# Three-branch gated convolution and attention block with output projection and normalisation

A Trainium2 kernel in raw Bass, and a series of changes to it. Each change is traced through the code, then its result is given.

The kernel walks a 2048-row sequence in four chunks of 512 rows, with five engine programs written in raw form and ordered only by semaphores. For each chunk TensorE projects the normalised input through streamed weights split into a high and a low part, computes attention scores and values, and projects the branch outputs; VectorE forms and merges the gated products, and ScalarE and VectorE write the two parts of the merged sum to `mTh` and `mTl`. The output projection runs in `fin_part`: eight weight tiles, four for each 512-column half, accumulate into the four banks of `FIN_BANKS[half]` and count on `fin_done`. VectorE adds each bank to the residual rows in `xres` and counts on `fin_freed`; ScalarE squares the rows (`rsq_done`), GpSimd takes the power, VectorE scales (`row_ready`) and the sync engine stores. The last chunk has its own tail, which treats rows 2 and 3 in two column halves so that less work is left after the final matmul.

## The inputs

The reference program's inputs, by name, type and shape:

~~~text
x: float32 [1, 2048, 1024]
norm_g: float32 [1, 1024]
w_in: float32 [1, 1024, 8704]
gate_b: float32 [1, 3072]
conv_a_w: float32 [1, 31, 512]
conv_a_b: float32 [1, 512]
ln_a_g: float32 [1, 512]
ln_a_b: float32 [1, 512]
w_a_out: float32 [1, 512, 1024]
lam_q1: float32 [1, 64]
lam_k1: float32 [1, 64]
lam_q2: float32 [1, 64]
lam_k2: float32 [1, 64]
subln_g: float32 [1, 128]
w_b_out: float32 [1, 512, 1024]
conv_c_w: float32 [1, 3, 512]
w_c_out: float32 [1, 512, 1024]
w_o: float32 [1, 1024, 1024]
final_g: float32 [1024]
~~~

## The kernel

This version passes the check below. Parts that the changes do not touch are left out, as marked.

~~~python
from contextlib import ExitStack
import concourse.bass as bass
from concourse import mybir
import numpy as np
F32 = mybir.dt.float32
F32R = mybir.dt.float32r
ALU = mybir.AluOpType
ACT = mybir.ActivationFunctionType
AX = mybir.AxisListType
P = 128
D = 1024
SEQ = 2048
CHUNK = 512
NCHUNK = SEQ // CHUNK
NT = CHUNK // P
KT = D // P
H = 4
KB = 4
TAPS_A = 31
TAPS_C = 3
HALO_A = TAPS_A - 1
HALO_C = TAPS_C - 1
HEAD_TILES = 11
Q_, K_, AG, AV, V_, AZ, CC_, BZ, CX, CB, CZ = range(HEAD_TILES)
M_OUT = 8
NORM_EPS = 1e-6
SUBLN_EPS = 1e-5
LAM_INIT = 0.8 - 0.6 * 1.0
MASKED = -(2.0 ** 100)
FLT_MAX = float(np.finfo(np.float32).max)
OMAX = 2.0 ** 64
OSCALE = 2.0 ** -4
QSCALE = 0.125
COL_CW = 0
COL_CB = COL_CW + H * TAPS_A
COL_LG = COL_CB + H
COL_LB = COL_LG + H
COL_CC = COL_LB + H
COL_GB = COL_CC + H * TAPS_C
COL_SG = COL_GB + 3 * M_OUT
COL_NG = COL_SG + 1
COLS = COL_NG + KT
W_SLOTS = 3
W_GA = H * HEAD_TILES
W_MID = W_GA + M_OUT
W_YA = W_MID + 3 * M_OUT
W_FIN = W_YA + M_OUT // 2
WO_T = 8
W_CHUNK = W_FIN + WO_T
PARTS = 6
FIN_SIGNALS = WO_T + 3
SPAN = PARTS * W_CHUNK
END = SPAN * NCHUNK
HEAD_STEPS = PARTS * HEAD_TILES
G_GA = H * HEAD_TILES
G_MID = G_GA + M_OUT
G_YA = G_MID + 4 * M_OUT
G_CHUNK = G_YA + M_OUT
BANK_CHUNK = G_CHUNK // 2
def bank(r):
    return (r + 1) % 2
def bank_use(c, r):
    return BANK_CHUNK * c + r // 2
def head_group(h, idx):
    return HEAD_TILES * h + idx
def gate_group(m, g):
    return G_GA + m if g == 0 else G_MID + 4 * m + g - 1
def y_group(m, g):
    return G_YA + m if g == 0 else G_MID + 4 * m + 1 + g
def weight_slot(c, i):
    return (W_CHUNK * c + i) % W_SLOTS
# ... lines 72 to 78 left out
def units_before(c):
    return sum(16 * (k + 1) for k in range(c))
def unit(c, h, t, j):
    return units_before(c) + (h * NT + t) * (c + 1) + j
def head_at(c, h):
    return H * c + h
def tile_at(c, h, t):
    return 16 * c + 4 * h + t
def score_slot(c, h, t, j):
    return unit(c, h, t, j) % 2
def score_use(c, h, t, j):
    return unit(c, h, t, j) // 2
def width(c, t, j):
    return CHUNK if j < c else (t + 1) * P
def loads_before(c, h, j):
    return H * (c - 1 - j) + h
def pair_at(c, h, q):
    return 2 * (H * c + h) + q
def turns_in(c):
    return 4 * c + 3
def turns_before(c):
    return sum(H * turns_in(k) for k in range(c))
def turned(c, h, q, j, g):
    return turns_before(c) + h * turns_in(c) + q * (2 * c + 1) + 2 * j + g
def turned_blocks(c, q, j, g):
    return [(b, i) for b in (2 * g, 2 * g + 1) for i in range(2) if j < c or b <= 2 * q + i]
def many_at(c, h, t):
    return 16 * (c - 1) + 4 * h + t
def wdiff_at(c, h, t):
    return 16 * (c - 1) + 4 * h + t + 1
SCORE_AT = 17
SCORE_SPAN = 55
MAX_LAG = (1, 1, 1, 1)
EXP_LAG = (2, 2, 2, 2)
MAX_ODD = (-15, -5, -3, -1)
EXP_ODD = (-14, -4, -1, -1)
WDIFF_LAG = (3, 3, 3, 3)
WEXP_LAG = (4, 4, 4, 4)
SUM_LAG = (5, 5, 5, 5)
SCALE_LAG = (6, 6, 4, 6)
COMB_LAG = (8, 7, 7, 7)
TURN_LAG = (12, 11, 10, 10)
TURN_GAP = (8, 6, 4, 3)
HI_LAG = (0, 0, 0, -1)
LO_LAG = (1, 1, 1, 0)
PV_LAG = (4, 4, 4, 4)
OCOPY_LAG = (5, 5, 5, 5)
CLAMP_LAG = (6, 6, 6, 6)
OSQ_LAG = (7, 7, 7, 7)
OSUM_LAG = (10, 10, 10, 9)
OVAR_LAG = (11, 11, 11, 10)
OPOW_LAG = (11, 11, 11, 11)
OSCALE_LAG = (13, 13, 13, 12)
STORE_LAG = (0, 14, 14, 13)
BACK_LAG = (0, 24, 24, 24)
ZB_LAG = (0, 32, 32, 32)
ZBHI_LAG = (0, 33, 33, 33)
ZBLO_LAG = (0, 34, 34, 34)
DIRECT_SPREAD = (19, 15, 15, 15)
DIRECT_ZB = (19, 16, 16, 16)
DIRECT_HI = (20, 17, 17, 17)
DIRECT_LO = (21, 18, 18, 18)
Q_LO_AT = 3
K_LO_AT = 1
Z_AT = 1
VTURN_AT = 42
VHI_AT = 43
VLO_AT = 44
ZCHI_AT = 69
ZCLO_AT = 70
LN_AT = (408, 408, 408, 414)
LN_CENTER_AT = 2
LN_SQ_AT = 3
LN_ADD_AT = 5
LN_VAR_AT = 10
LN_POW_AT = 10
LN_SPREAD_AT = 13
LN_APPLY_AT = 15
LN_TANH_AT = 18
LN_PROD_AT = 21
ZA_HI_AT = 23
ZA_LO_AT = 24
X_LOAD_AT = (436, 440)
XN_AT = (452, 444, 444, 0)
XS_AT = (468, 460, 460, 0)
XT_LOADS = 4
XT_LOAD_AT = (459, 451, 451, 0)
XT_LOAD_STEP = 6
XRES_STEP = 4
XT_AT = (469, 461, 461, 0)
XT_STEP = 5
XT_HI = 1
XT_LO = 2
GATE_END = PARTS * (W_GA + 1)
MID_STEPS = 3 * PARTS
MID_AT = PARTS * W_MID
YA_AT = PARTS * W_YA
FIN_AT = PARTS * W_FIN
def score_step(c, h, t, j):
    return HEAD_STEPS * h + SCORE_AT + (t * (c + 1) + j) * SCORE_SPAN // (4 * (c + 1) - 1)
# ... lines 179 to 185 left out
UNITS = [unit_table(c) for c in range(NCHUNK)]
def units_at(c, p):
    return UNITS[c].get(p, ())
def units_of(c, p, odd):
    return [(h, t, j) for h, t, j in units_at(c, p) if (t * (c + 1) + j) % 2 == odd]
def tiles_at(c, p):
    return [(h, t) for h, t, j in units_at(c, p) if j == c]
# ... lines 193 to 201 left out
TURNED = [turned_table(c) for c in range(NCHUNK)]
def turned_at(c, p):
    return TURNED[c].get(p, ())
def pairs_at(c, p):
    return [(h, q) for h, q, j, g in turned_at(c, p) if j == c and g == q]
SPARE = 14
def direct(c, h, q):
    return c == 0 or (h, q) == (H - 1, 1)
def direct_at(c, p, lag):
    return [u for u in pairs_at(c, p - lag[c]) if direct(c, *u)]
def far_at(c, p, lag):
    return [u for u in pairs_at(c, p - lag[c]) if not direct(c, *u)]
def spreads_before(c, h, q):
    return 2 * h + q if c == 0 else 2 * H + c - 1
def stores_before(c, h, q):
    return (2 * H - 1) * (c - 1) + 2 * h + q
STORES = (2 * H - 1) * (NCHUNK - 1)
# ... lines 219 to 238 left out
HEAD_TAPS = (58, 46, 24, 0)
HEADS_FROM = 40
HEADS_TO = 264
AFTER_FROM = 268
DVE_SPLITS = 44
DVE_SPLIT_AT = 3
OPENING_LAG = 2
OPENING = [(r, k - OPENING_LAG * r) for k in range(KT + OPENING_LAG) for r in range(2)
# ... lines 247 to 260 left out
ROOMS = [room_table(c) for c in range(NCHUNK)]
TAPS = [tap_table(c) for c in range(NCHUNK)]
# ... lines 263 to 276 left out
TURN = turn_table()
LAST_O = [TURN["s", c, H - 1, 1] for c in range(NCHUNK)]
def build(nc, x, x_t, w_stream, cols, final_g, lam_v, out, kd, vd, ws, rs):
    with ExitStack() as ctx:
        def sb(name, shape, dt=F32):
            return ctx.enter_context(nc.sbuf_tensor(name, shape, dt))
        def psum(name, shape):
            return ctx.enter_context(nc.psum_tensor(name, shape, F32))
        def sem(name):
            return ctx.enter_context(nc.semaphore(name))
        hT = sb("hT", [P, 2, KT, CHUNK], F32R)
        KM = sb("KM", [P, 2, SEQ], F32R)
        VM = sb("VM", [P, SEQ // P, 2 * P], F32R)
        mTh = KM[:, :, :].rearrange("p m (k n) -> p (m k) n", n=CHUNK)
        mTl = VM[:, :, :].rearrange("p (m k) n -> p m (k n)", m=M_OUT)
        PX = sb("PX", [P, 2, KB, 2, CHUNK])
        xres = PX[:, 1, :, :, :].rearrange("p t m n -> p t (m n)")
        ZA = sb("ZA", [P, 2, KB, CHUNK], F32R)
        QM = ZA[:, 0, 0:2, :]
        AT = ZA[:, 1, :, :].rearrange("p (u a) n -> p u a n", u=2)
        ZB = sb("ZB", [P, 2, KB, CHUNK], F32R)
        ZC = sb("ZC", [P, 2, KB, CHUNK], F32R)
        Wraw = sb("Wraw", [P, 2, D])
        Wp = sb("Wp", [P, W_SLOTS, 2, D], F32R)
        SZA = sb("SZA", [P, H, CHUNK])
        UC = sb("UC", [P, H, CHUNK])
        UA = sb("UA", [P, H * (HALO_A + CHUNK)])
        U4 = UA[:, :].rearrange("p (h n) -> p h n", h=H)
        AS = UA[:, 0:H * CHUNK].rearrange("p (h n) -> p h n", h=H)
        ffull = UA[:, D:2 * D]
        V2 = sb("V2", [P, HALO_C + CHUNK])
        VT = V2[:, 0:CHUNK]
        ACCS = sb("ACCS", [P, 2, CHUNK])
        ACC, ACC2 = ACCS[:, 0, :], ACCS[:, 1, :]
        junk = ACCS[:, :, :].rearrange("p a n -> p (a n)")
        CT = sb("CT", [P, CHUNK])
        lamt = CT[:, 0:256].rearrange("p (a n) -> p a n", n=64)
        Y = sb("Y", [P, CHUNK])
        TG = sb("TG", [P, 2, CHUNK])
        SZB = sb("SZB", [P, CHUNK])
        LT = [SZB[:, :], Y[:, :], ACC2, VT]
# ... lines 318 to 339 left out
        PJ = [psum(f"PJ{b}", [P, CHUNK]) for b in range(2)]
        SC = [psum(f"SC{b}", [P, 2, CHUNK]) for b in range(2)]
        TB = psum("TB", [P, CHUNK])
        OB = psum("OB", [P, CHUNK])
        FIRST_BANKS = [OB, SC[1][:, 1, :]]
        FIN_BANKS = [[SC[0][:, 0, :], SC[0][:, 1, :], SC[1][:, 0, :], SC[1][:, 1, :]],
# ... lines 346 to 377 left out
            sem("ln_var"), sem("ln_pow"), sem("ln_diag"), sem("ln_bcast"), sem("ln_n"), sem("ln_tanh"))
        zaf_ready, za_hi, za_lo = sem("zaf_ready"), sem("za_hi"), sem("za_lo")
        s_ready, acc_ready, mt_hi, mt_lo = sem("s_ready"), sem("acc_ready"), sem("mt_hi"), sem("mt_lo")
        xsq_done, xvar_ready, xpow_done, x_diag_ready = (
            sem("xsq_done"), sem("xvar_ready"), sem("xpow_done"), sem("x_diag_ready"))
        x_spread_done, h_full, h_hi, h_lo = sem("x_spread_done"), sem("h_full"), sem("h_hi"), sem("h_lo")
        half_square, factor_ready, half_scaled = sem("half_square"), sem("factor_ready"), sem("half_scaled")
        rsq_done, rvar_ready, rpow_done, row_ready = (
            sem("rsq_done"), sem("rvar_ready"), sem("rpow_done"), sem("row_ready"))
        const_pool = sem("const_pool")
        lam_dot, lam_exp = sem("lam_dot"), sem("lam_exp")
        dve_step = sem("dve_step")
        def room(r):
            return PX[:, r // (2 * KB), r // 2 % KB, r % 2, :]
        def probs(c, h, t, j, m):
            return room(ROOMS[c][0][h, t, j, m][0])
        def room_free(eng, done):
            if done is not None:
                eng.wait_ge(comb_done if done[0] == "comb" else t_done, done[1])
        def pair_rooms(c):
            if c > 0:
                return [Wraw[:, 0, k * 2 * P:(k + 1) * 2 * P] for k in range(4)]
            return [room(SPARE + k // 2)[:, k % 2 * 2 * P:(k % 2 + 1) * 2 * P] for k in range(4)]
        OV = Wraw[:, 1, 0:2 * P]
        O2 = OB[:, :].rearrange("p (a n) -> p a n", a=2)
        def gate_a(c, m):
            return room(ROOMS[c][1][m][0])
        def merged(m):
            return PX[:, 1, m % 4, m // 4, :]
        def xrow(t):
            return (SZA if t < 2 else UC)[:, 2 * (t % 2):2 * (t % 2) + 2, :].rearrange("p a n -> p (a n)")
        xdiag = SZB
        def xt(c, k):
            return PX[:, 0, k // 2, k % 2, :] if c == 0 else (SZA if k < 4 else UC)[:, k % 4, :]
        def pj(c, r):
            return FIRST_BANKS[r] if c == 0 and r < 2 else PJ[bank(r)]
        def wait(eng, s, v):
            if v > 0:
                eng.wait_ge(s, v)
        def weight_used(eng, c, i):
            if i < W_FIN:
                eng.wait_ge(group_done, G_CHUNK * c + last_group(i) + 1)
            elif i < W_CHUNK - 1:
                eng.wait_ge(fin_done, FIN_SIGNALS * c + i - W_FIN + 1)
            else:
                eng.wait_ge(fin_done, FIN_SIGNALS * (c + 1))
        block = ctx.enter_context(nc.Block())
        @block.sync
        def _(sp):
            def load_raw(w):
                wait(sp, w_lo, w - 1)
                sp.dma_start(Wraw[:, w % 2, :], w_stream[w, :, :]).then_inc(w_loaded[w % 2], 16)
            def store_split(w):
                k = w % W_SLOTS
                sp.wait_ge(w_lo, w + 1)
                sp.dma_start(ws[w, :, :, :], Wp[:, k, :, :].bitcast(F32)).then_inc(w_stored[k], 16)
            def load_split(c, i):
                k, before = weight_slot(c, i), W_CHUNK * c + i - W_SLOTS
# ... lines 436 to 438 left out
                if c == 1:
                    sp.wait_ge(w_stored[i % W_SLOTS], 16 * (i // W_SLOTS + 1))
                sp.dma_start(Wp[:, k, :, :].bitcast(F32), ws[i, :, :, :]).then_inc(w_back[k], 16)
            def load_x(c, t):
                if t < 2:
                    wait(sp, zaf_ready, H * c)
                else:
                    wait(sp, za_lo, H * c)
                sp.dma_start(xrow(t), x[0, c * CHUNK + t * P:c * CHUNK + (t + 1) * P, :]).then_inc(x_loaded[t], 16)
            def load_xt(c, q):
                n = KT // XT_LOADS
# ... lines 450 to 456 left out
            def load_xres(c, t):
                sp.wait_ge(mt_lo, M_OUT * (c + 1))
                sp.dma_start(xres[:, t, :], x[0, c * CHUNK + t * P:c * CHUNK + (t + 1) * P, :]
                             ).then_inc(xres_loaded[t], 16)
            def load_keys(c, h, j):
                if h == 0:
                    sp.wait_ge(fin_done, FIN_SIGNALS * c)
                    sp.wait_ge(k_stored, 16 * H * c)
                else:
# ... lines 466 to 468 left out
            def load_values(c, h, j):
                if h == 0:
                    sp.wait_ge(fin_done, FIN_SIGNALS * c)
                    sp.wait_ge(v_stored, 16 * H * c)
                else:
# ... lines 474 to 481 left out
            def store_values(c, h):
                sp.wait_ge(tb_free, TURN["v", c, h] + 1)
                sp.dma_start(vd[h, :, NT * c:NT * (c + 1), :],
                             VM[:, NT * c:NT * (c + 1), :].bitcast(F32)).then_inc(v_stored, 16)
            def store_rows(c, t):
                sp.wait_ge(row_ready, NT * c + t + 1)
                sp.dma_start(out[0, c * CHUNK + t * P:c * CHUNK + (t + 1) * P, :], xres[:, t, :]
                             ).then_inc(out_stored, 16)
            for t in range(NT):
                load_x(0, t)
# ... lines 492 to 502 left out
            for c in range(NCHUNK):
                for p in range(SPAN):
# ... lines 505 to 536 left out
                    if p == LN_AT[c] + LN_POW_AT + 1:
                        sp.wait_ge(var_done, c + 1)
                        sp.dma_start(ffull, final_g[0:1, :].to_broadcast([P, D])).then_inc(f_loaded, 16)
                    if c < NCHUNK - 1:
                        if p == X_LOAD_AT[0]:
# ... lines 542 to 546 left out
                        for q in range(XT_LOADS):
                            if p == XT_LOAD_AT[c] + XT_LOAD_STEP * q:
                                load_xt(c + 1, q)
                    for t in range(NT):
                        if p == FIN_AT + 5 + XRES_STEP * t:
                            load_xres(c, t)
            c = NCHUNK - 1
            for t in (0, 1):
                store_rows(c, t)
            for t in (2, 3):
                rows = out[0, c * CHUNK + t * P:c * CHUNK + (t + 1) * P, :]
                sp.wait_ge(half_scaled, t - 1)
                sp.dma_start(rows[:, 0:CHUNK], xres[:, t, 0:CHUNK]).then_inc(out_stored, 16)
                sp.wait_ge(row_ready, NT * c + t + 1)
                sp.dma_start(rows[:, CHUNK:D], xres[:, t, CHUNK:D]).then_inc(out_stored, 16)
            sp.wait_ge(out_stored, 16 * (NT * NCHUNK + 2))
            sp.wait_ge(k_stored, 16 * H * (NCHUNK - 1))
            sp.wait_ge(scale_stored, 16 * STORES)
            sp.wait_ge(v_stored, 16 * H * (NCHUNK - 1))
        @block.tensor
        def _(pe):
            def weight_ready(c, i):
                if c == 0:
                    pe.wait_ge(w_lo, i + 1)
                else:
                    k, w = weight_slot(c, i), W_CHUNK * c + i
                    pe.wait_ge(w_back[k], 16 * (w // W_SLOTS - (W_CHUNK - 1 - k) // W_SLOTS))
            def project(c, r, i, ktiles, rhs, lo, hi, off=0):
                slot = weight_slot(c, i)
                for n in range(lo, hi):
                    k, q = divmod(n, 3)
                    wt = Wp[:, slot, 1 if q == 2 else 0, off + k * P:off + (k + 1) * P]
                    mm = pe.matmul(pj(c, r)[:, :], wt, rhs[:, 1 if q == 1 else 0, k, :],
                                   start=(n == 0), stop=(n == 3 * ktiles - 1))
                if hi == 3 * ktiles:
                    mm.then_inc(group_done, 1)
            def free_bank(c, r):
                if r == 1:
                    wait(pe, fin_freed, 8 * c)
                if c > 0 or r > 3:
                    wait(pe, pj_free[bank(r)], bank_use(c, r))
            def opening_part(p):
                for n in range(4 * p, 4 * p + 4):
# ... lines 590 to 595 left out
                    project(0, r, r, KT, hT, 3 * k + q, 3 * k + q + 1)
            def row_part(c, r, i, part):
                if part == 0:
                    weight_ready(c, i)
                    free_bank(c, r)
                project(c, r, i, KT, hT, 4 * part, 4 * part + 4)
            def y_part(c, m, g, i, part, off):
                r = y_group(m, g)
                if part == 0:
# ... lines 605 to 609 left out
                        pe.wait_ge(zc_lo, H * (c + 1))
                    if m == 0 and g == 0:
                        pe.wait_ge(za_lo, H * (c + 1))
                project(c, r, i, KB, (ZA, ZB, ZC)[g], 4 * part, 4 * part + 4, off)
            def fin_part(c, i, part):
                half, w = i // 4, W_FIN + i
                if c == NCHUNK - 1 and i >= WO_T - 2:
                    last_rows_part(c, i, part)
                    return
                if part == 0:
                    weight_ready(c, w)
                    if half == 0:
                        pe.wait_ge(mt_lo, M_OUT * c + 2 * (i + 1))
                    if i == 0:
                        for k in range(2):
                            pe.wait_ge(sc_free[k], units_before(c + 1) // 2)
                    if i == 4:
                        pe.wait_ge(ln_var, c + 1)
                        pe.wait_ge(pj_free[0], BANK_CHUNK * (c + 1))
                for n in range(4 * part, 4 * part + 4):
                    t, kk, q = n // 6, n // 3 % 2, n % 3
                    k = 2 * (i % 4) + kk
                    if i == 4 and n in (12, 18):
                        pe.wait_ge(fin_freed, 8 * c + t - 1)
                    mm = pe.matmul(FIN_BANKS[half][t], (mTl if q == 1 else mTh)[:, k, t * P:(t + 1) * P],
                                   Wp[:, weight_slot(c, w), 1 if q == 2 else 0, kk * CHUNK:(kk + 1) * CHUNK],
                                   start=(k == 0 and q == 0), stop=(k == KT - 1 and q == 2))
                    if n % PARTS == PARTS - 1 and (i == WO_T - 1 or t == NT - 1):
                        mm.then_inc(fin_done, 1)
            def last_rows_part(c, i, part):
                for n in range(24 * (i - WO_T + 2) + 4 * part, 24 * (i - WO_T + 2) + 4 * part + 4):
                    t, a, kk, q = n // 12, n // 6 % 2, n // 3 % 2, n % 3
                    k, w = KT - 4 + 2 * a + kk, W_FIN + WO_T - 2 + a
                    if n in (0, 6):
                        weight_ready(c, w)
                    mm = pe.matmul(FIN_BANKS[1][t], (mTl if q == 1 else mTh)[:, k, t * P:(t + 1) * P],
                                   Wp[:, weight_slot(c, w), 1 if q == 2 else 0, kk * CHUNK:(kk + 1) * CHUNK],
                                   start=False, stop=(k == KT - 1 and q == 2))
                    if n % 12 == 11:
                        mm.then_inc(fin_done, 1)
            def spread_scales(c):
                if c > 0:
                    pe.wait_ge(tb_free, LAST_O[c - 1] + 1)
                    pe.wait_ge(ln_n, H * c)
                for t in range(NT):
                    pe.wait_ge(x_diag_ready, NT * c + t + 1)
                    mm = pe.matmul(TB[:, t * P:(t + 1) * P], onesf[:, :], xdiag[:, t * P:(t + 1) * P],
                                   start=True, stop=True)
                mm.then_inc(x_spread_done, 1)
            def scores(c, h, t, j):
                pair = [(t, j), divmod(t * (c + 1) + j + 1, c + 1)]
                if t == 0 and j == 0:
                    for r in (head_group(h, K_), head_group(h, Q_)):
                        pe.wait_ge(pj_free[bank(r)], bank_use(c, r) + 1)
                    wait(pe, fin_freed, 8 * c)
                for t, j in pair:
                    if t == 0 and j < c:
                        pe.wait_ge(k_loaded[j], 16 * (loads_before(c, h, j) + 1))
                    wait(pe, sc_free[score_slot(c, h, t, j)], score_use(c, h, t, j))
                for t, j in pair:
                    k, w = score_slot(c, h, t, j), width(c, t, j)
                    for n, (ql, kl) in enumerate(((0, 0), (0, 1), (1, 0))):
                        for m in range(2):
                            rows = slice(64 * m, 64 * m + 64)
                            mm = pe.matmul(SC[k][:, m, 0:w], QM[rows, ql, t * P:(t + 1) * P],
                                           KM[rows, kl, j * CHUNK:j * CHUNK + w], start=(n == 0),
                                           stop=(n == 2))
                    mm.then_inc(qk_done, 1)
            def turn_a(c, h, q, j, g):
                pe.wait_ge(comb_done, unit(c, h, 2 * q + 1, j) + 1)
                wait(pe, tb_free, TURN["u", c, h, q, j, g])
                for n, (b, i) in enumerate(turned_blocks(c, q, j, g)):
                    mm = pe.transpose(TB[:, n * P:(n + 1) * P],
                                      probs(c, h, 2 * q + i, j, 0)[:, b * P:(b + 1) * P], identf[:, :])
                mm.then_inc(t_done, 1)
            def times_v(c, h, q, j, g):
                n = pair_at(c, h, q)
# ... lines 687 to 689 left out
                if first:
                    wait(pe, ob_free, n)
                    if h == 0 and q == 0:
                        wait(pe, fin_freed, 8 * c)
                    if q == 0:
                        pe.wait_ge(tb_free, TURN["v", c, h] + 1)
# ... lines 696 to 705 left out
                pe.matmul(O2[:, 0, d1], lo1, AT[:, u % 2, 0, a1], start=False, stop=False)
                pe.matmul(O2[:, 0, :], lo, AT[:, u % 2, 0, a0], start=False, stop=last).then_inc(pv_done, 1)
            def sum_squares(c, h, q):
                squares = pair_rooms(c)[1]
                pe.wait_ge(osq_done, pair_at(c, h, q) + 1)
                wait(pe, tb_free, TURN["o", c, h, q])
                for i in range(2):
                    mm = pe.matmul(TB[:, i:i + 1], squares[:, i * P:(i + 1) * P], onesf[:, 0:1], start=True, stop=True)
                mm.then_inc(osum_done, 1)
            def spread_o(c, h, q):
                pe.wait_ge(on_ready, pair_at(c, h, q) + 1)
                wait(pe, tb_free, TURN["s", c, h, q])
                for i in range(2):
                    mm = pe.transpose(TB[:, i * P:(i + 1) * P], ost[:, 5, i:i + 1].to_broadcast([P, P]), identf[:, :])
                mm.then_inc(o_spread, 1)
            def turn_values(c, h):
                r = head_group(h, V_)
                pe.wait_ge(pj_free[bank(r)], bank_use(c, r) + 1)
                wait(pe, tb_free, TURN["v", c, h])
                for b in range(NT):
                    mm = pe.transpose(TB[:, b * P:(b + 1) * P], VT[:, b * P:(b + 1) * P], identf[:, :])
                mm.then_inc(v_turned, 1)
            def ln_means(c):
                pe.wait_ge(ln_sum, c + 1)
                pe.wait_ge(tb_free, LAST_O[c] + 1)
                pe.matmul(TB[:, :], onesn[:, :], Y[:, :], start=True, stop=True).then_inc(ln_mean, 1)
            def ln_vars(c):
                pe.wait_ge(ln_sqsum, 3 * (c + 1))
                pe.wait_ge(ob_free, 2 * H * (c + 1))
                for t in range(NT):
                    mm = pe.matmul(OB[:, t:t + 1], AS[:, 0, t * P:(t + 1) * P], onesn[:, 0:1], start=True, stop=True)
                mm.then_inc(var_done, 1)
            def ln_spread(c):
                pe.wait_ge(ln_diag, c + 1)
                pe.wait_ge(ln_d, H * (c + 1))
                pe.matmul(TB[:, :], onesf[:, :], ACC, start=True, stop=True).then_inc(ln_bcast, 1)
            pe.wait_ge(const_pool, 7)
            spread_scales(0)
            for c in range(NCHUNK):
                if c > 0:
                    pe.wait_ge(h_lo, KT * (c + 1))
                for p in range(SPAN):
                    for h in range(H):
# ... lines 749 to 784 left out
        def _(act):
# ... lines 786 to 792 left out
            def x_square(c, t):
                act.wait_ge(x_loaded[t], 16 * (c + 1))
                wait(act, xsq_done, NT * c + t)
                act.activation(junk, xrow(t), ACT.Square, accum_out=xst[:, 0, t:t + 1]).then_inc(xsq_done, 1)
            def x_hi(c, k):
                act.wait_ge(h_full, KT * c + k + 1)
                if k == 0 and c > 0:
                    act.wait_ge(group_done, G_CHUNK * (c - 1) + gate_group(M_OUT - 1, 2) + 1)
                act.activation(hT[:, 0, k, :], xt(c, k), ACT.Copy).then_inc(h_hi, 1)
# ... lines 802 to 861 left out
            def weight_exp(c, h, t):
                act.wait_ge(wdiff_ready, many_at(c, h, t) + 1)
                act.activation(wexp[:, t % 2, 0:c + 1, :], wexp[:, t % 2, 0:c + 1, :], ACT.Exp).then_inc(wexp_done, 1)
# ... lines 865 to 883 left out
            def o_square(c, h, q):
                squares = pair_rooms(c)[1]
                act.wait_ge(o_ready, pair_at(c, h, q) + 1)
                act.activation(squares, squares, ACT.Square, scale=OSCALE).then_inc(osq_done, 1)
            def store_scales(c, h, q):
                act.wait_ge(on_ready, pair_at(c, h, q) + 1)
                act.dma_start(rs[stores_before(c, h, q), :, :].rearrange("i p -> p i"), ost[:, 5, :],
                              allow_slow_non_contiguous=True).then_inc(scale_stored, 16)
# ... lines 892 to 919 left out
            def ln_square(c, h):
                act.wait_ge(ln_d, H * c + h + 1)
                act.activation(AS[:, h, :], UC[:, h, :], ACT.Square).then_inc(ln_sq, 1)
            def ln_tanh_part(c, h):
                act.wait_ge(ln_n, H * c + h + 1)
                if h == 0:
                    act.wait_ge(zc_lo, H * (c + 1))
                    act.wait_ge(zb_lo, 2 * H * (c + 1))
                act.activation(LT[h], UC[:, h, :], ACT.Tanh, scale=0.5).then_inc(ln_tanh, 1)
            def za_hi_part(c, h):
                act.wait_ge(zaf_ready, H * c + h + 1)
                act.activation(ZA[:, 0, h, :], UC[:, h, :], ACT.Copy).then_inc(za_hi, 1)
            def merged_hi(c, m):
                act.wait_ge(acc_ready, M_OUT * c + m + 1)
                if m == 0 and c < NCHUNK - 1:
                    act.wait_ge(k_stored, 16 * H * (c + 1))
                act.activation(mTh[:, m, :], merged(m), ACT.Copy, scale=0.5).then_inc(mt_hi, 1)
            def row_square(c, t):
                act.wait_ge(fin_freed, 8 * c + NT + t + 1)
                wait(act, rsq_done, NT * c + t)
                act.activation(junk, xres[:, t, :], ACT.Square, accum_out=rst[:, 0, t:t + 1]).then_inc(rsq_done, 1)
            for t in range(NT):
                x_square(0, t)
# ... lines 943 to 1006 left out
                            row_square(c - 1, t)
                        if c + 1 < NCHUNK and p == XN_AT[c] + 2 * t:
                            x_square(c + 1, t)
                    k, r = divmod(p - XT_AT[c] - XT_HI, XT_STEP)
                    if c + 1 < NCHUNK and r == 0 and 0 <= k < KT:
                        x_hi(c + 1, k)
            c = NCHUNK - 1
            for t in (2, 3):
                act.wait_ge(fin_freed, 8 * c + NT)
                act.activation(ACCS[:, t - 2, :], xres[:, t, 0:CHUNK], ACT.Square, accum_out=xst[:, 0, t:t + 1]
                               ).then_inc(half_square, 1)
            act.wait_ge(half_square, 2)
            for t in (0, 1):
                row_square(c, t)
            for t in (2, 3):
                act.wait_ge(rsq_done, NT * c + t)
                act.wait_ge(fin_freed, 8 * c + NT + t + 1)
                act.activation(junk[:, CHUNK:D], xres[:, t, CHUNK:D], ACT.Square, accum_out=rst[:, 0, t:t + 1]
                               ).then_inc(rsq_done, 1)
            for t in (2, 3):
                act.wait_ge(factor_ready, t - 1)
                act.activation(xres[:, t, 0:CHUNK], xrow(t)[:, 0:CHUNK], ACT.Copy, scale=rst[:, 5, t:t + 1]
                               ).then_inc(half_scaled, 1)
        @block.gpsimd
        def _(pool):
            def split_lo(w):
                k = w % W_SLOTS
                pool.wait_ge(w_hi, w + 1)
                pool.tensor_tensor(Wp[:, k, 1, :], Wraw[:, w % 2, :], Wp[:, k, 0, :].bitcast(F32),
                                   ALU.subtract).then_inc(w_lo, 1)
            def x_power(c, t):
                pool.wait_ge(xvar_ready, NT * c + t + 1)
                pool.tensor_tensor(xst[:, 4, t:t + 1], xst[:, 2, t:t + 1], nhalf[:, 0:1], ALU.pow).then_inc(xpow_done, 1)
            def row_power(c, t):
                pool.wait_ge(rvar_ready, NT * c + t + 1)
                pool.tensor_tensor(rst[:, 4, t:t + 1], rst[:, 2, t:t + 1], nhalf[:, 0:1], ALU.pow).then_inc(rpow_done, 1)
            def o_power(c, h, q):
                pool.wait_ge(ovar_ready, pair_at(c, h, q) + 1)
                pool.tensor_tensor(ost[:, 4, :], ost[:, 2, :], nhalf[:, 0:2], ALU.pow).then_inc(opow_done, 1)
            def ln_power(c):
                pool.wait_ge(ln_var, c + 1)
                pool.tensor_tensor(lnst[:, 3, :], lnst[:, 1, :], nhalf[:, 0:4], ALU.pow).then_inc(ln_pow, 1)
            def zb_lo_pair(c, h, q):
                k = slice(2 * P * q, 2 * P * (q + 1))
                pool.wait_ge(zb_hi, pair_at(c, h, q) + 1)
                pool.tensor_tensor(ZB[:, 1, h, k], pair_rooms(c)[3], ZB[:, 0, h, k].bitcast(F32), ALU.subtract).then_inc(zb_lo, 1)
            def zc_lo_part(c, h):
                pool.wait_ge(zc_hi, head_at(c, h) + 1)
                pool.tensor_tensor(ZC[:, 1, h, :], CT[:, :], ZC[:, 0, h, :].bitcast(F32),
                                   ALU.subtract).then_inc(zc_lo, 1)
            def za_lo_part(c, h):
                pool.wait_ge(za_hi, H * c + h + 1)
                pool.tensor_tensor(ZA[:, 1, h, :], UC[:, h, :], ZA[:, 0, h, :].bitcast(F32),
                                   ALU.subtract).then_inc(za_lo, 1)
            pool.memset(identf[:, :], 0.0).then_inc(const_pool, 1)
            pool.memset(onesf[:, :], 1.0).then_inc(const_pool, 1)
# ... lines 1063 to 1100 left out
        def _(dve):
            steps = {"n": 0}
            tap_done = {}
            def step(ins):
                ins.then_inc(dve_step, 1)
                steps["n"] += 1
                dve.wait_ge(dve_step, steps["n"])
            def clamp(st, t, ready):
                step(dve.tensor_scalar(st[:, 1, t:t + 1], st[:, 0, t:t + 1], 1.0 / D, NORM_EPS, ALU.mult, ALU.add))
                dve.tensor_scalar(st[:, 3, t:t + 1], st[:, 1, t:t + 1], FLT_MAX, None, ALU.is_le)
                dve.tensor_scalar(st[:, 2, t:t + 1], st[:, 1, t:t + 1], FLT_MAX, None, ALU.min).then_inc(ready, 1)
            def split_lo(w):
                k = w % W_SLOTS
                dve.wait_ge(w_hi, w + 1)
                wait(dve, w_lo, w)
                dve.tensor_tensor(Wp[:, k, 1, :], Wraw[:, w % 2, :], Wp[:, k, 0, :].bitcast(F32),
                                  ALU.subtract).then_inc(w_lo, 1)
            def x_clamp(c, t):
                dve.wait_ge(xsq_done, NT * c + t + 1)
                clamp(xst, t, xvar_ready)
# ... lines 1121 to 1136 left out
            def x_lo(c, k):
                dve.wait_ge(h_full, KT * c + k + 1)
                dve.wait_ge(h_hi, KT * c + k + 1)
                dve.tensor_tensor(hT[:, 1, k, :], xt(c, k), hT[:, 0, k, :].bitcast(F32),
                                  ALU.subtract).then_inc(h_lo, 1)
# ... lines 1142 to 1150 left out
            def weight_diff(c, h, t):
                J = c + 1
# ... lines 1153 to 1158 left out
            def scale_factors(c, h, t):
                J = c + 1
# ... lines 1161 to 1242 left out
            def tile(c, h, idx):
# ... lines 1244 to 1287 left out
                elif idx == CZ:
                    dve.scalar_tensor_tensor(out=CT[:, :], in0=TG[:, 0, :], scalar=1.0, in1=src[:, :],
                                             op0=ALU.add, op1=ALU.mult).then_inc(pj_free[b], 1)
                    dve.wait_ge(pj_free[b], use + 1)
                    dve.scalar_tensor_tensor(out=CT[:, :], in0=Y[:, :], scalar=0.5, in1=CT[:, :],
                                             op0=ALU.mult, op1=ALU.mult).then_inc(zcf_ready, 1)
            def conv_tap(c, h, k):
# ... lines 1295 to 1309 left out
                if k == TAPS_A - 1:
                    dve.wait_ge(dve_step, tap_done[k])
                    dve.tensor_tensor(UC[:, h, :], ACC, ACC2, ALU.add).then_inc(conv_done, 1)
                    if h >= 2:
                        sum_heads(c, h)
# ... lines 1315 to 1329 left out
            def ln_add_square(c, h):
                dve.wait_ge(ln_sq, H * c + h + 1)
                wait(dve, ln_sqsum, 3 * c + h - 1)
                dve.tensor_tensor(AS[:, 0, :], AS[:, 0, :], AS[:, h, :], ALU.add).then_inc(ln_sqsum, 1)
            def ln_clamp(c):
                dve.wait_ge(var_done, c + 1)
                step(dve.tensor_scalar(lnst[:, 0, :], OB[:, 0:NT], NORM_EPS, None, ALU.add))
                dve.tensor_scalar(lnst[:, 2, :], lnst[:, 0, :], FLT_MAX, None, ALU.is_le)
                dve.tensor_scalar(lnst[:, 1, :], lnst[:, 0, :], FLT_MAX, None, ALU.min).then_inc(ln_var, 1)
            def ln_scale(c):
                dve.wait_ge(ln_pow, c + 1)
# ... lines 1341 to 1345 left out
            def ln_apply(c, h):
# ... lines 1347 to 1350 left out
                dve.tensor_scalar(UC[:, h, :], UC[:, h, :], col[:, COL_LG + h:COL_LG + h + 1],
                                  col[:, COL_LB + h:COL_LB + h + 1], ALU.mult, ALU.add).then_inc(ln_n, 1)
            def ln_product(c, h):
                dve.wait_ge(ln_tanh, H * c + h + 1)
# ... lines 1355 to 1359 left out
            def product(c, m, g):
# ... lines 1361 to 1375 left out
                dve.scalar_tensor_tensor(out=dst, in0=gate_src, scalar=1.0, in1=PJ[b][:, :],
                                         op0=ALU.add, op1=ALU.mult).then_inc(pj_free[b], 1)
                if g != 1:
                    dve.wait_ge(pj_free[b], bank_use(c, r) + 1)
                    if g == 2:
                        y = y_group(m, 1)
                        dve.wait_ge(pj_free[bank(y)], bank_use(c, y) + 1)
                    dve.tensor_tensor(merged(m), merged(m), CT[:, :], ALU.add).then_inc(
                        acc_ready if g == 0 else s_ready, 1)
            def merged_lo(c, m):
                if m == 0 and c < NCHUNK - 1:
                    dve.wait_ge(v_stored, 16 * H * (c + 1))
                dve.wait_ge(mt_hi, M_OUT * c + m + 1)
                dve.scalar_tensor_tensor(out=mTl[:, m, :], in0=merged(m), scalar=0.5, in1=mTh[:, m, :].bitcast(F32),
                                         op0=ALU.mult, op1=ALU.subtract).then_inc(mt_lo, 1)
            def add_rows(c, half, t):
                dve.wait_ge(fin_done, FIN_SIGNALS * c + (4 if half == 0 else WO_T - (c == NCHUNK - 1) + t))
                if half == 0:
                    dve.wait_ge(xres_loaded[t], 16 * (c + 1))
                dst = xres[:, t, half * CHUNK:(half + 1) * CHUNK]
                dve.tensor_tensor(dst, dst, FIN_BANKS[half][t], ALU.add).then_inc(fin_freed, 1)
            def row_clamp(c, t):
                dve.wait_ge(rsq_done, NT * c + t + 1)
                clamp(rst, t, rvar_ready)
            def row_scale(c, t):
                if t == 0:
                    dve.wait_ge(f_loaded, 16 * (c + 1))
                dve.wait_ge(rpow_done, NT * c + t + 1)
                dve.wait_ge(rvar_ready, NT * c + t + 1)
                step(dve.tensor_tensor(rst[:, 5, t:t + 1], rst[:, 4, t:t + 1], rst[:, 3, t:t + 1], ALU.mult))
                dve.scalar_tensor_tensor(out=xres[:, t, :], in0=xres[:, t, :], scalar=rst[:, 5, t:t + 1],
                                         in1=ffull, op0=ALU.mult, op1=ALU.mult).then_inc(row_ready, 1)
            x_clamp(0, 0)
            for t in range(1, NT):
# ... lines 1410 to 1511 left out
                    k, r = divmod(p - XT_AT[c], XT_STEP)
                    if c + 1 < NCHUNK and r == 0 and 0 <= k < KT:
                        x_full(c + 1, k)
                    k, r = divmod(p - XT_AT[c] - XT_LO, XT_STEP)
                    if c + 1 < NCHUNK and r == 0 and 0 <= k < KT:
                        x_lo(c + 1, k)
            c = NCHUNK - 1
            def last_clamp(t):
                dve.wait_ge(rsq_done, NT * c + t + 1)
                step(dve.scalar_tensor_tensor(out=rst[:, 1, t:t + 1], in0=rst[:, 0, t:t + 1], scalar=1.0 / D,
                                              in1=xst[:, 1, t:t + 1], op0=ALU.mult, op1=ALU.add))
                dve.tensor_scalar(rst[:, 3, t:t + 1], rst[:, 1, t:t + 1], FLT_MAX, None, ALU.is_le)
                dve.tensor_scalar(rst[:, 2, t:t + 1], rst[:, 1, t:t + 1], FLT_MAX, None, ALU.min).then_inc(rvar_ready, 1)
            def last_scale(t):
                dve.wait_ge(rpow_done, NT * c + t + 1)
                dve.wait_ge(rvar_ready, NT * c + t + 1)
                dve.tensor_tensor(rst[:, 5, t:t + 1], rst[:, 4, t:t + 1], rst[:, 3, t:t + 1], ALU.mult
                                  ).then_inc(factor_ready, 1)
                dve.wait_ge(factor_ready, t - 1)
                dve.scalar_tensor_tensor(out=xres[:, t, CHUNK:D], in0=xres[:, t, CHUNK:D], scalar=rst[:, 5, t:t + 1],
                                         in1=ffull[:, CHUNK:D], op0=ALU.mult, op1=ALU.mult).then_inc(row_ready, 1)
            dve.wait_ge(f_loaded, 16 * (c + 1))
            dve.wait_ge(za_lo, H * (c + 1))
            dve.wait_ge(fin_freed, 8 * c + NT)
            dve.wait_ge(half_square, 2)
            for t in (2, 3):
                dve.tensor_tensor(xrow(t)[:, 0:CHUNK], xres[:, t, 0:CHUNK], ffull[:, 0:CHUNK], ALU.mult)
                dve.tensor_scalar(xst[:, 1, t:t + 1], xst[:, 0, t:t + 1], 1.0 / D, NORM_EPS, ALU.mult, ALU.add)
            add_rows(c, 1, 0)
            row_clamp(c, 0)
            add_rows(c, 1, 1)
            row_scale(c, 0)
            row_clamp(c, 1)
            add_rows(c, 1, 2)
            row_scale(c, 1)
            last_clamp(2)
            add_rows(c, 1, 3)
            last_scale(2)
            last_clamp(3)
            last_scale(3)
def pack_weights(w_in, w_a, w_b, w_c, w_o):
    tiles = []
    def in_tile(c0):
        return w_in[:, c0:c0 + P].reshape(KT, P, P).transpose(1, 0, 2).reshape(P, D)
    def y_tile(w, m):
        return w[:, m * P:(m + 1) * P].reshape(KB, P, P).transpose(1, 0, 2).reshape(P, KB * P)
    a_val, a_gate, a_z, q, k, v, b_z, c_b, c_c, c_x, c_z, gates = [512 * i for i in range(12)]
    for h in range(H):
        for c0 in (q, k, a_gate, a_val, v, a_z, c_c, b_z, c_x, c_b, c_z):
            tiles.append(in_tile(c0 + h * P))
    for m in range(M_OUT):
        tiles.append(in_tile(gates + m * P))
    for m in range(M_OUT):
        tiles.append(in_tile(gates + D + m * P))
        tiles.append(in_tile(gates + 2 * D + m * P))
        tiles.append(np.concatenate([y_tile(w_b, m), y_tile(w_c, m)], axis=1))
    for m in range(0, M_OUT, 2):
        tiles.append(np.concatenate([y_tile(w_a, m), y_tile(w_a, m + 1)], axis=1))
    for half in range(2):
        cols = w_o[:, half * CHUNK:(half + 1) * CHUNK].reshape(KT // 2, 2, P, CHUNK)
        for i in range(KT // 2):
            tiles.append(cols[i].transpose(1, 0, 2).reshape(P, D))
    return np.ascontiguousarray(np.stack(tiles))
def pack_columns(p):
    def block(a):
        a = a.reshape(-1, H, P)
        return a.transpose(2, 1, 0).reshape(P, -1)
# ... lines 1579 to 1582 left out
def kernel(**inputs):
# ... lines 1584 to 1595 left out
    args = [nc.dram_tensor(k, a.shape, F32, kind="ExternalInput").ap() for k, a in arrays.items()]
    args.append(nc.dram_tensor("out", (1, SEQ, D), F32, kind="ExternalOutput").ap())
    kd = nc.dram_tensor("keys", (H, P, 2, SEQ), F32, kind="Internal").ap()
    vd = nc.dram_tensor("values", (H, P, SEQ // P, 2 * P), F32, kind="Internal").ap()
    ws = nc.dram_tensor("split_weights", (W_CHUNK, P, 2, D), F32, kind="Internal").ap()
    rs = nc.dram_tensor("output_scales", (STORES, 2, P), F32, kind="Internal").ap()
# ... lines 1602 to 1605 left out
~~~

## The check

Each version is built for the chip and then run in the instruction-level simulator with its race detector on. The run must end, and the outputs must be finite and agree with the reference within bounds. A version can fail by a data race (a PSUM bank conflict among them), a semaphore race, a deadlock, NaN or inf, wrong values, a read of memory that it has not written, or a refusal by the build. The simulator fills memory that was never written with NaN and refuses most reads of bytes that still belong to an earlier tile.

## Change 1, to the kernel above

~~~diff
--- before.py
+++ after.py
@@ -1019,7 +1019,6 @@
             for t in (0, 1):
                 row_square(c, t)
             for t in (2, 3):
-                act.wait_ge(rsq_done, NT * c + t)
                 act.wait_ge(fin_freed, 8 * c + NT + t + 1)
                 act.activation(junk[:, CHUNK:D], xres[:, t, CHUNK:D], ACT.Square, accum_out=rst[:, 0, t:t + 1]
                                ).then_inc(rsq_done, 1)
~~~

In the ScalarE tail for the last chunk, the change removes the wait on `rsq_done` ahead of the squares of rows 2 and 3 into `junk[:, CHUNK:D]`. Two things are to be checked: whether the remaining wait on `fin_freed` implies that every earlier write of `junk` has completed, and whether each `rsq_done` increment still arrives in the row order that `row_clamp` and `last_clamp` count on.

`junk` covers all 1024 columns of `ACCS`. With c = 3, the two half-row squares write it first, and `act.wait_ge(half_square, 2)` holds ScalarE until both are complete. `row_square` then rewrites it for rows 0 and 1. Row 2's square waits for `fin_freed` 31, raised by `add_rows(c, 1, 2)`, which VectorE issues after the wait of `row_clamp(c, 1)` for `rsq_done` 14. Row 3's square waits for 32, from `add_rows(c, 1, 3)`, issued after the wait of `last_clamp(2)` for `rsq_done` 15. The Trainium skill page "PSUM — Partial Sum Buffer" gives VectorE a strict FIFO queue, so each earlier write of `junk` has completed.

`rsq_done` stands at 12 before these rows. Row 1's square waits for 13 in `row_square`, row 2 starts after 14 and row 3 after 15 by the chain above. The increments therefore read 13, 14, 15 and 16 in row order, which are the values that `row_clamp` and `last_clamp` await. Neither `add_rows` call needs the square that waits for it, so no circle forms.

Verdict: it passes the check.

Result: the version passed the check.

## Change 2, to the kernel above

~~~diff
--- before.py
+++ after.py
@@ -1389,7 +1389,7 @@
                 dve.scalar_tensor_tensor(out=mTl[:, m, :], in0=merged(m), scalar=0.5, in1=mTh[:, m, :].bitcast(F32),
                                          op0=ALU.mult, op1=ALU.subtract).then_inc(mt_lo, 1)
             def add_rows(c, half, t):
-                dve.wait_ge(fin_done, FIN_SIGNALS * c + (4 if half == 0 else WO_T - (c == NCHUNK - 1) + t))
+                dve.wait_ge(fin_done, FIN_SIGNALS * c + (4 if half == 0 else WO_T + t))
                 if half == 0:
                     dve.wait_ge(xres_loaded[t], 16 * (c + 1))
                 dst = xres[:, t, half * CHUNK:(half + 1) * CHUNK]
~~~

The change makes `add_rows` wait in the last chunk's second half for the same `fin_done` offset, `WO_T + t`, as in every other chunk. Two things are to be checked: whether the increments from `fin_part` and `last_rows_part` in the last chunk reach the value awaited for each `t`, and whether each awaited value marks the final matmul into `FIN_BANKS[1][t]`.

Chunks 0 to 2 leave `fin_done` at 3 × 11 = 33. In the last chunk `fin_part` runs tiles 0 to 5 and signals once for each, at `t == NT - 1`, giving 39. `last_rows_part` signals where `n % 12 == 11` over 48 matmuls, so four times, ending at 43. The second half of `add_rows` awaits 33 + 8 + t, that is 41, 42, 43 and 44. The value 44 is never reached.

The increments 40, 41, 42 and 43 mark the final matmuls into `FIN_BANKS[1][t]` for t = 0 to 3. Rows 0 to 2 therefore await a value one step later than their own, which is safe, and row 3 awaits one that marks nothing.

VectorE stops at `add_rows(c, 1, 3)` with `fin_freed` at 24 + 4 + 3 = 31. ScalarE waits for 32 before row 3's square, ahead of the copies that raise `half_scaled`. The sync engine has stored rows 0 and 1 and waits for `half_scaled` 1. TensorE has no further matmul to issue, so all three stay parked.

Verdict: it deadlocks.

Result: the version deadlocked.

~~~text
DeadlockException: Deadlock detected!
simulate(): machine quiescent with 11 timeline(s) still parked — deadlock:
  Core 0: DVE is stuck at I-23515 (TensorTensor, kernel.py:1396): fin_done (Sem135) is 43 and must be >= 44. Everything found on this core that adds to it has run; PE I-13760 (Matmult, kernel.py:645) is the last in program order.
  Core 0: PE is stuck at I-23539 (EventSemaphore, just after kernel.py:645): barrier_Pool_Activation_PE_DVE_SP_release (Sem97) is 0 and must be >= 1. PL I-23546 (EventSemaphore) would add 4, but comes 4 instructions after I-17511, where PL is stuck.
  Core 0: SP is stuck at I-1304 (DMACopy, kernel.py:559): half_scaled (Sem205) is 0 and must be >= 1. ACT I-17143 (Activation, kernel.py:1028) would add 1, but comes 1 instruction after I-17141, where ACT is stuck; 1 more instruction would add to it.
[cut]
~~~

## Change 3, on top of change 1

~~~diff
--- before.py
+++ after.py
@@ -1013,9 +1013,8 @@
             c = NCHUNK - 1
             for t in (2, 3):
                 act.wait_ge(fin_freed, 8 * c + NT)
-                act.activation(ACCS[:, t - 2, :], xres[:, t, 0:CHUNK], ACT.Square, accum_out=xst[:, 0, t:t + 1]
+                act.activation(junk[:, 0:CHUNK], xres[:, t, 0:CHUNK], ACT.Square, accum_out=xst[:, 0, t:t + 1]
                                ).then_inc(half_square, 1)
-            act.wait_ge(half_square, 2)
             for t in (0, 1):
                 row_square(c, t)
             for t in (2, 3):
~~~

The change sends both half-row squares of the ScalarE tail to `junk[:, 0:CHUNK]` and removes that engine's wait on `half_square` before `row_square`. Two things are to be checked: whether the two half-row squares' writes of `junk[:, 0:CHUNK]` are ordered with respect to each other, and whether the `fin_freed` wait in `row_square` implies that both have completed before `junk` is rewritten.

Both half-row squares carry the same wait, `act.wait_ge(fin_freed, 8 * c + NT)`, which is 28. VectorE raises that value with the four first-half `add_rows` calls, before either square starts, so it says nothing about one square against the other. Both now write the same 512 columns, `junk[:, 0:CHUNK]`, in `ACCS`. The square of row 3 is issued straight after that of row 2, with no wait on `half_square` 1 between them, and the Trainium skill page "ScalarE: Activation LUTs" states that back-to-back activations overlap. The second write of `ACCS` is therefore unordered against the first, which the race detector refuses.

The second place holds. VectorE passes `dve.wait_ge(half_square, 2)` before `add_rows(c, 1, 0)`, which raises `fin_freed` to 29, and `row_square(c, 0)` waits for 29. Both squares are complete by then.

Only the check's rule is broken: the sums go to separate columns of `xst`, and nothing reads those squares from `junk`, so a chip would not be harmed.

Verdict: it fails with a data race.

Result: the version failed with a data race.

~~~text
RaceCondition: Single-core race (core 0)
WRITE(ACCS) without proper synchronization with prior op WRITE(ACCS) which is Activation instruction #1296, but this WRITE is only synchronized with Activation instructions through #1295.
Prior Instruction I-17126 : ACT Activation wait:S[fin_freed]>=28 out=[dt.float32@ACCS_set:[[1024, 128], [1, 512]], dt.float32@xst_set+2:[[24, 128], [1, 1]]] in=[dt.float32@PX_set+6144:[[8192, 128], [1, 512]], 0, 1, 0] func=ActivationFunctionType.Square  update:S[half_square]++1
Current Instruction I-17128 : ACT Activation wait:S[fin_freed]>=28 out=[dt.float32@ACCS_set:[[1024, 128], [1, 512]], dt.float32@xst_set+3:[[24, 128], [1, 1]]] in=[dt.float32@PX_set+7168:[[8192, 128], [1, 512]], 0, 1, 0] func=ActivationFunctionType.Square  update:S[half_square]++1
~~~
